# A change to a kernel

A Trainium2 kernel in Tile. Each change is traced through the code before it is run; then its result is given, and at the end why.

## The inputs

From the reference program:

~~~python
D_MODEL = 1024
BATCH = 1
SEQ = 2048
DEPTH = 1
DEC_BATCH = 8
DEC_SEQ = 1
PAST_LEN = 16384
PAGE_SIZE = 128
EPS = 1e-6
D_LRU = D_MODEL
LRU_BLOCKS = 8
LRU_BW = D_LRU // LRU_BLOCKS
LRU_C = 8.0
CONV_W = 4
GLA_HEADS = 4
GLA_DV = D_MODEL // GLA_HEADS
GLA_DK = GLA_DV // 2
GLA_RANK = 16
GLA_TAU = 16.0
GLA_CHUNK = 64
D_GLA = GLA_HEADS * GLA_DV
D_MIX = D_LRU + D_GLA
IN_SIZES = (D_LRU, D_LRU, GLA_HEADS * GLA_DK, GLA_HEADS * GLA_DK, D_GLA, GLA_RANK, D_GLA)
D_IN = sum(IN_SIZES)
SPLITS = [int(s) for s in np.cumsum(IN_SIZES)[:-1]]
kernel_name = "hymba_rglru_gla_adaln_step"
_drawn_inputs = setup_inputs
def setup_inputs(seed: int = 0) -> dict:
    key = jax.random.key(seed)
    ks = jax.random.split(key, 24)
    nrm = lambda k, s, sc: jax.random.normal(k, s, jnp.float32) * sc
    u = jax.random.uniform(ks[14], (DEPTH, D_LRU), jnp.float32, 0.9, 0.999)
    s = u ** (1.0 / LRU_C)
    lru_lambda = jnp.log(s) - jnp.log1p(-s)
    return {
        "x_prompt": nrm(ks[0], (BATCH, SEQ, D_MODEL), 1.0),
        "x_sample": nrm(ks[1], (DEC_BATCH, DEC_SEQ, D_MODEL), 1.0),
        "state_lru_h": nrm(ks[2], (DEPTH, DEC_BATCH, D_LRU), 0.5),
        "state_lru_conv": nrm(ks[3], (DEPTH, DEC_BATCH, CONV_W - 1, D_LRU), 1.0),
        "state_gla": nrm(ks[4], (DEPTH, DEC_BATCH, GLA_HEADS, GLA_DK, GLA_DV), 1.0),
        "c_prompt": nrm(ks[5], (BATCH, D_MODEL), 1.0),
        "c_sample": nrm(ks[6], (DEC_BATCH, D_MODEL), 1.0),
        "g_norm": 1.0 + nrm(ks[7], (DEPTH, D_MODEL), 0.02),
        "w_ada": nrm(ks[8], (DEPTH, D_MODEL, 3 * D_MODEL), 0.5 * D_MODEL ** -0.5),
        "b_ada": nrm(ks[9], (DEPTH, 3 * D_MODEL), 0.02),
        "w_in": nrm(ks[10], (DEPTH, D_MODEL, D_IN), D_MODEL ** -0.5),
        "conv_w": nrm(ks[11], (DEPTH, CONV_W, D_LRU), CONV_W ** -0.5),
        "conv_b": nrm(ks[12], (DEPTH, D_LRU), 0.02),
        "w_gate_x": nrm(ks[13], (DEPTH, LRU_BLOCKS, LRU_BW, LRU_BW), LRU_BW ** -0.5),
        "b_gate_x": nrm(ks[15], (DEPTH, D_LRU), 0.02),
        "w_gate_a": nrm(ks[16], (DEPTH, LRU_BLOCKS, LRU_BW, LRU_BW), LRU_BW ** -0.5),
        "b_gate_a": nrm(ks[17], (DEPTH, D_LRU), 0.02),
        "lru_lambda": lru_lambda,
        "w_gla_g2": nrm(ks[18], (DEPTH, GLA_RANK, GLA_HEADS * GLA_DK), GLA_RANK ** -0.5),
        "b_gla_g2": nrm(ks[19], (DEPTH, GLA_HEADS * GLA_DK), 0.02),
        "g_gla_norm": 1.0 + nrm(ks[20], (DEPTH, GLA_HEADS, GLA_DV), 0.02),
        "w_out": nrm(ks[21], (DEPTH, D_MIX, D_MODEL), D_MIX ** -0.5),
        "g_final": 1.0 + nrm(ks[22], (D_MODEL,), 0.02),
    }
def setup_inputs(seed=0):
    import zlib
    import numpy as np
    out = dict(_drawn_inputs(seed))
    spreads = {}
    factors = {'b_gate_x': 8.0, 'b_gate_a': 8.0, 'b_gla_g2': 5.926, 'g_gla_norm': 8.0, 'g_final': 2.796}
    for name, (base, spread) in spreads.items():
        noise = np.random.default_rng([zlib.crc32(name.encode()), seed]).standard_normal(out[name].shape)
        drawn = base * np.exp(spread * noise) if base else spread * noise
        out[name] = __import__('jax').numpy.asarray(drawn.astype(out[name].dtype))
    for name, factor in factors.items():
        out[name] = (out[name] * factor).astype(out[name].dtype)
    return out
~~~

## The kernel

This version passes the check below. Parts that the changes do not touch are left out, as marked.

~~~python
import heapq
from contextlib import ExitStack, contextmanager
import concourse.bass as bass
import concourse.tile as tile
from concourse import mybir
from concourse._compat import with_exitstack
F32 = mybir.dt.float32
F32R = mybir.dt.float32r
I32 = mybir.dt.int32
AF = mybir.ActivationFunctionType
OP = mybir.AluOpType
P = 128
D = 1024
KT = D // P
T = 2048
TH = T // 2
NS = 8
# ... lines 18 to 28 left out
SEGS = ((0, 512), (512, 512))
# ... lines 30 to 40 left out
def hybrid_kernel(ctx, tc, i, o):
    nc = tc.nc
    V, S, G, PE, SP = nc.vector, nc.scalar, nc.gpsimd, nc.tensor, nc.sync
    const = ctx.enter_context(tc.tile_pool(name="const", bufs=1))
    dpool = ctx.enter_context(tc.tile_pool(name="dpool", bufs=1, space=bass.MemoryType.DRAM))
    psum = ctx.enter_context(tc.tile_pool(name="psum", bufs=1, space=bass.MemoryType.PSUM))
    def acc():
        return psum.tile([P, 512], F32, tag="acc", name="acc", bufs=4)
    def tps():
        return psum.tile([P, 512], F32, tag="tp", name="tp", bufs=2)
# ... lines 51 to 56 left out
    od = [dpool.tile([8, P, TH], F32, tag=f"od{n}", name="od") for n in range(2)]
# ... lines 58 to 63 left out
    cp = p1.enter_context(tc.tile_pool(name="cp", bufs=1))
# ... lines 65 to 67 left out
    wp = xp = None
    def open_wp():
        nonlocal wp, xp
        wp = wpx.enter_context(tc.tile_pool(name="wp", bufs=2, reuse_waits="tile"))
# ... lines 72 to 74 left out
            wp.tile([P, 1088], F32, tag="wr", name="place")
        xp = wpx.enter_context(tc.tile_pool(name="xp", bufs=2, reuse_waits="tile"))
        for _ in range(2):
            xp.tile([P, TH + NS], F32, tag="xt", name="place")
# ... lines 79 to 81 left out
    V.tensor_scalar(ident, jp, 0.0, None, op0=OP.is_equal)
# ... lines 83 to 98 left out
    sc = cp.tile([P, KT, 32], F32, tag="sc", name="sc")
# ... lines 100 to 105 left out
    lc2 = cp.tile([P, KT], F32, name="lc2")
    lc4 = cp.tile([P, KT], F32, name="lc4")
# ... lines 108 to 112 left out
    last = {}
    @contextmanager
    def in_order(sp=False):
        traced = nc.cur_bb.bb.instructions
        before = {id(x) for x in traced}
        yield
        for x in list(traced):
            if id(x) in before or x.engine == SP.engine and not sp:
                continue
            if x.engine in last:
                tc.add_manual_dep(x, last[x.engine].name, mybir.DependencyInfo(
                    mybir.DependencyClass.NoSync, mybir.DependencyReason.DATA), reason="in_order")
            last[x.engine] = x
    def rsqrt(pool, out, ss, n, rows, scale):
# ... lines 127 to 129 left out
        V.tensor_scalar(x, ss, scale, EPS, op0=OP.mult, op1=OP.add)
        V.tensor_scalar(t.bitcast(I32), x.bitcast(I32), 1, None, op0=OP.logical_shift_right)
# ... lines 132 to 136 left out
    gls = hnp.tile([P, TH + NS], F32R, name="gls")
    for c in (0, 512, TH + NS - 512):
# ... lines 139 to 156 left out
        def tile(self, shape, dtype, tag=None, name=None, bufs=1):
            key = tag or name
            n = 1
            for m in shape[1:]:
                n *= m
            size = n // 2 if dtype == mybir.dt.bfloat16 else n
            if key not in self.tags:
                own = []
                for _ in range(bufs):
                    k = next(k for k, u in enumerate(self.used) if u + size <= 4096)
                    own.append((k, self.used[k]))
                    self.used[k] += (size + 7) // 8 * 8
                self.tags[key] = [own, 0, size]
            e = self.tags[key]
            assert size <= e[2], (key, size, e)
            k, a = e[0][e[1] % len(e[0])]
            e[1] += 1
            t = self.places[k][:shape[0], a:a + size]
            if dtype != F32R:
                t = t.bitcast(dtype)
            if len(shape) > 2:
                names = "abcdef"[:len(shape) - 1]
                t = t.rearrange(f"p ({' '.join(names)}) -> p {' '.join(names)}", **dict(zip(names, shape[1:])))
            return t
# ... lines 181 to 204 left out
    def apply(pt, t0, k, m, low=True):
# ... lines 206 to 208 left out
        for j, kt in enumerate(k):
            S.activation(f[:, j * w:(j + 1) * w], pt[:, j * w:(j + 1) * w], AF.Identity,
                         scale=Gm[:, kt, 8:9], bias=Sh[:, kt, 8:9])
# ... lines 212 to 219 left out
    def apply_first(pt, k, split):
        split(1)
        f = xp.tile([P, 512], F32, tag="f512", name="hnf").rearrange("p (k t) -> p k t", t=256)
        for j, kt in enumerate(k):
            y = pt[:, j * 256:(j + 1) * 256]
            S.activation(part(0, kt, slice(0, 256)), y, AF.Identity, scale=Gm[:, kt, 8:9], bias=Sh[:, kt, 8:9])
# ... lines 226 to 231 left out
    zsam = cp.tile([P, 24, NS], F32, name="zsam")
# ... lines 233 to 238 left out
    def sample_cols(raw, n, dst, tmp, bank, units=0.5):
# ... lines 240 to 244 left out
        def turn():
# ... lines 246 to 248 left out
            for a, (d, scale) in enumerate(dst):
                V.tensor_scalar(d, po[:, a * NS:(a + 1) * NS], scale, None, op0=OP.mult)
# ... lines 251 to 262 left out
            raw = wp.tile([P, 1088], F32, tag="wr", name="wr")[:, :nk * n].rearrange("p (k n) -> p k n", n=n)
# ... lines 264 to 287 left out
        raw = wp.tile([P, 1088], F32, tag="wr", name="wr")[:, :nk * n].rearrange("p (k n) -> p k n", n=n)
# ... lines 289 to 345 left out
    def constants():
# ... lines 347 to 352 left out
        S.activation(la, la, AF.Exp, scale=-1.0)
        S.activation(la, la, AF.Ln, bias=1.0)
        V.tensor_scalar(lb, vecT[:, :, R_LAM], 0.0, None, op0=OP.min)
        V.tensor_tensor(la, lb, la, op=OP.subtract)
        V.tensor_scalar(lc2, la, 4.0, None, op0=OP.mult)
        V.tensor_scalar(lc4, la, -2.0, None, op0=OP.mult)
# ... lines 359 to 366 left out
        V.tensor_tensor(g2r, g2r, g2h.bitcast(F32), op=OP.subtract)
# ... lines 368 to 375 left out
    with tc.tile_pool(name="ada", bufs=1, side="right") as ap:
# ... lines 377 to 403 left out
        xt45 = [xp.tile([P, TH + NS], F32, tag="xt", name="xt")[:, :D] for t in range(2)]
# ... lines 405 to 439 left out
        with in_order():
# ... lines 441 to 446 left out
            S.activation(s9, pc, AF.Tanh, scale=0.5)
# ... lines 448 to 480 left out
    def first_head():
# ... lines 482 to 544 left out
        with tc.issue_after(last[V.engine]), tc.issue_after(last[S.engine]):
# ... lines 546 to 567 left out
    def spill(y, ct, half, c0, q=S):
        t0 = (half * TH + c0) // P
        q.dma_start(mixd[t0:t0 + 4, :, ct].rearrange("t p c -> p t c"), y.rearrange("p (t c) -> p t c", c=P))
    def behind(q):
        return tc.issue_after(next(x for x in reversed(list(nc.cur_bb.bb.instructions)) if x.engine == q.engine))
    pend = []
    clock = [0, 0]
    def after(units, fn, gla=False):
        clock[1] += 1
        heapq.heappush(pend, (clock[0] + units, clock[1], fn, gla))
# ... lines 578 to 610 left out
    def low_dma(out, src):
        with behind(SP):
            SP.dma_start(out, src)
    def out_weights(hp, then):
        def begin(q):
            g = hp.tile([P, 2, 256], F32, tag="g", name="g")
            bt = hp.tile([P, 2, 256], F32, tag="p", name="bt")
            with behind(SP):
# ... lines 619 to 627 left out
        def load(s):
            q, f, m = where(s)
            r = hp.tile([P, 2, 2, 256], F32, tag="r", name="r", bufs=2)
            with behind(SP):
# ... lines 632 to 635 left out
        def step(s, r, g):
# ... lines 637 to 640 left out
            last = s % 8 == 7
            ahead = None if last else load(s + 1)
            def split(n, x):
# ... lines 644 to 646 left out
                after(0.5, lambda: low_dma(wd2[n, :, :, m, c], p.bitcast(F32)))
            def store():
                for x, k in ((r.rearrange("p a b n -> p (a b) n"), 0), (t, 4)):
                    n = x.shape[1] - f
                    low_dma(wd[f, k:k + n, :, m, c].rearrange("k p n -> p k n"), x[:, :n])
# ... lines 652 to 661 left out
            if not last:
# ... lines 663 to 666 left out
    def low_rank(src, r, t0, pool=None):
# ... lines 668 to 673 left out
        def turn48():
            if t0 == TH:
# ... lines 676 to 681 left out
            if q == 3 or t0 == TH:
# ... lines 683 to 685 left out
    def sample_values(h, w, n):
# ... lines 687 to 700 left out
        if n > DV:
            r = slice(96, 96 + NS)
            return low_rank(ps[r, DV - 3 * n4:n4], r, TH)
# ... lines 704 to 734 left out
    def decay(h, c0, n):
# ... lines 736 to 741 left out
        S.activation(e, ps, AF.Abs, bias=b2)
        V.tensor_scalar(xb, ps, b2, 0.0, op0=OP.add, op1=OP.min)
        S.activation(e, e, AF.Exp, scale=-1.0)
        S.activation(e, e, AF.Ln, bias=1.0)
        V.tensor_tensor(xb, xb, e, op=OP.subtract)
        return xb
    def gla_decay(half, h, s, begin=None, b=None):
        c0, n = SEGS[s]
# ... lines 750 to 765 left out
        S.activation(f[:, :1 + nch], f[:, :1 + nch], AF.Exp, scale=1.0 / 16)
        V.tensor_tensor(b3, b3, mid[:, :nch, None].to_broadcast([P, nch, P]), op=OP.subtract)
        e2 = gp.tile([P, 512], F32, tag="e", name="e", bufs=2)
        S.activation(e2[:, :npr], b[:, :npr], AF.Exp, scale=-1.0 / 16)
        S.activation(b[:, :npr], b[:, :npr], AF.Exp, scale=1.0 / 16)
        return b, e2, f
    def gla_qk(h, s, wq, wk, dec, pk=None, pq=None):
        c0, n = SEGS[s]
# ... lines 774 to 776 left out
        V.tensor_tensor(e2, pk, e2, op=OP.mult)
# ... lines 778 to 786 left out
    def sample_decay(h):
        smp = gp.tile([P, NS], F32, tag="smp", name="smp", bufs=2)
        S.activation(smp, decay(h, TH, NS), AF.Exp, scale=1.0 / 16)
        return smp
    def gla_start(half, h, s, prep):
        qi, ki, f = prep
        c0, n = SEGS[s]
# ... lines 794 to 810 left out
        on = xp.tile([P, TH + NS], F32, tag="xt", name="on")[:, :TH].rearrange("p (c n) -> p c n", n=DV)
# ... lines 812 to 815 left out
    def gla_chunk(half, h, s, c, prep, run, v):
        qi, _, f = prep
        kT, on, ss = run
# ... lines 819 to 821 left out
        tt = SEGS[s][0] // P + c
# ... lines 823 to 839 left out
        _, on, ss = run
# ... lines 841 to 845 left out
    def sample_state(h, smp, b0, st, done, more):
        if b0 == 0:
            st[:] = [cp.tile([P, NS, 32], F32, tag="sc", name="qm"), gp.tile([P, DV], F32, tag="os", name="os")]
# ... lines 849 to 854 left out
        def update():
            with behind(S), behind(V):
                for n in range(4):
                    b = b0 + n
                    V.tensor_copy(qm[:, b, b:b + 1], qks[:, 0, h, b:b + 1])
                    S.activation(s0[:, n], s0[:, n], AF.Copy, scale=smp[:, b:b + 1])
# ... lines 861 to 873 left out
        V.tensor_tensor(os_, os_, po, op=OP.add)
# ... lines 875 to 887 left out
    def silu(z, src):
        S.activation(z, src, AF.Tanh, scale=0.5)
        V.scalar_tensor_tensor(z, z, 1.0, src, op0=OP.add, op1=OP.mult)
    def sample_heads(k):
# ... lines 892 to 894 left out
        def sampled():
# ... lines 896 to 899 left out
            for dt in range(2):
                ct = 2 * h + dt
                V.scalar_tensor_tensor(mixs[:, 8 + ct], pt[:, dt * NS:(dt + 1) * NS], gsc[:, ct:ct + 1],
                                       zsam[:, ct], op0=OP.mult, op1=OP.mult)
# ... lines 904 to 906 left out
    def gla_head(half, h, k, wv=None, w=None):
# ... lines 908 to 919 left out
        prep, zs = {}, {}
        step = 0.5
        def chunks(s, c):
# ... lines 923 to 937 left out
            elif half == 1 and not final:
                after(1.5, lambda: low_dma(o[4][0, 0, h], St[h]))
        def keep(s):
            def done(ct, dt, pt):
                ob = gp.tile([P, 512], F32, tag="ob", name="ob", bufs=half + 1)
                S.activation(ob, pt, AF.Copy, scale=gsc[:, ct:ct + 1])
                S.dma_start(od[half][ct, :, SEGS[s][0]:SEGS[s][0] + 512], ob)
            return done
        def gate(s):
            def done(ct, dt, pt):
                z = zs[s, dt]
                V.scalar_tensor_tensor(z, pt, gsc[:, ct:ct + 1], z, op0=OP.mult, op1=OP.mult)
                spill(z, 8 + ct, half, SEGS[s][0])
# ... lines 951 to 957 left out
        if not wv:
            if h == HEADS[0]:
                pk = project(wk, *SEGS[0])
# ... lines 961 to 975 left out
        if wv:
            modulate_samples(st, xsr)
            with tc.issue_after(last[V.engine]), tc.issue_after(last[S.engine]):
                constants()
        if final:
            wz = [weights(ZG + (2 * h + dt) * P, P) for dt in range(2)]
            z = [gp.tile([P, 2, 512], F32, tag=tag, name="z", bufs=2) for tag in ("vh", "vl")]
            for dt in range(2):
                for s in range(2):
                    silu(z[dt][:, s], project(wz[dt], *SEGS[s]))
                    zs[s, dt] = z[dt][:, s]
                    if half == 0 and s == 0:
                        tmp = gp.tile([P, P], F32, tag="kvt", name="tmp")
                        sample_cols(lambda kt: wz[dt][2][:, kt], P, [(zsam[:, 2 * h + dt], 1.0)], tmp, tps)
# ... lines 990 to 1001 left out
    def second_rows(sc, then):
        def load(p):
            x = [sc.tile([P, D], F32, tag=f"x{j}") for j in range(2)]
            for j in range(2):
                t0 = TH + (p + 4 * j) * P
# ... lines 1007 to 1011 left out
        def step(p, x, k):
            pt = turn(x, (k, k + 4))
            f = sc.tile([P, 4, P], F32, tag="f", bufs=2)
            for m in range(2):
                S.activation(f[:, 2 * m:2 * m + 2], pt[:, m * 256:(m + 1) * 256].rearrange("p (j t) -> p j t", j=2),
                             AF.Identity, scale=Gm[:, k + 4 * m, 8:9], bias=Sh[:, k + 4 * m, 8:9])
# ... lines 1018 to 1038 left out
    def sums(pool, then):
        def two():
            return [pool.tile([P, 512], F32, tag=tag, name=tag, bufs=2) for tag in ("f", "s")]
        def one(k):
# ... lines 1043 to 1046 left out
            def split():
                for op, x in ((S1, s1), (S2, s2)):
                    t = place[op]
                    with behind(S), behind(V):
# ... lines 1051 to 1067 left out
    tw = lp = None
    sx = ExitStack()
    def open_s():
        nonlocal tw, lp
# ... lines 1072 to 1082 left out
        lp = sx.enter_context(tc.tile_pool(name="lp", bufs=1, reuse_waits="tile"))
        for _ in range(4):
            lp.tile([P, 512], F32, tag="zs", name="place", bufs=4)
        lp.tile([P, 4, P], F32, tag="t2", name="place")
        for tag in ("xh", "xl"):
            lp.tile([P, 512], F32R, tag=tag, name="place")
        for tag in ("tx", "tg", "a"):
            lp.tile([P, TH], F32, tag=tag, name="place")
        for _ in range(2):
            lp.tile([P, TH], F32, tag="cv", name="place", bufs=2)
        lp.tile([P, 512 + 4], F32, tag="xa", name="place")
        lp.tile([P, 1], F32, tag="one", name="place")
# ... lines 1095 to 1097 left out
        return psum.tile([P, 512], F32, tag=("kv", "o")[banks[0]], name="gps", bufs=1)
    class Couple:
# ... lines 1100 to 1119 left out
        def slot(self, q):
            self.w[q] = tw.tile([P, 2, 4, P], F32R, tag=f"op{turns[1] % 7}", name="op")
            turns[1] += 1
            return self.w[q]
        def prepare(self, q):
            if self.src is not None:
                SP.dma_start(self.slot(q).bitcast(F32), self.src[q])
                return
            r = self.raw
            b11, b12, b21, b22 = [r[:, 4 * k:4 * k + 4, b] for k in range(2) for b in range(2)]
            def split(q, x):
                w = self.w[q]
                S.copy(w[:, 0], x)
                V.tensor_tensor(w[:, 1], x, w[:, 0].bitcast(F32), op=OP.subtract)
                if self.keep is not None:
                    after(1.5, lambda: SP.dma_start(self.keep[q], w.bitcast(F32)))
            if q == B11:
                self.slot(q)
                split(q, b11)
                if self.half == 0:
                    tmp = am.rearrange("p c t -> p (c t)")
                    if turns[3]:
                        turns[3] = 0
                        tmp = lp.tile([P, 512 + 4], F32, tag="xa", name="tmp")
                    sample_cols(lambda kt: r[:, kt].rearrange("p b n -> p (b n)"), 2 * P,
                                [(zsam[:, n], 1.0) for n in self.sam], tmp, gps)
                t = self.t2 = lp.tile([P, 4, P], F32, tag="t2", name="t2")
                G.tensor_tensor(b11, b12, b11, op=OP.subtract)
                G.tensor_tensor(t, b22, b11, op=OP.subtract)
                G.tensor_tensor(b12, b22, b12, op=OP.subtract)
            elif q == T2:
                self.slot(q)
                split(q, self.t2)
            elif q == T1:
                self.slot(q)
                split(q, b11)
                G.tensor_tensor(b11, b21, self.t2, op=OP.subtract)
            else:
                self.slot(q)
                split(q, {B21: b21, T3: b12, B22: b22, T4: b11}[q])
        keep = None
        def begin(self):
            pass
        def product(self, q):
            if q == 0:
                self.x = acc()
            elif q == 1:
                self.begin()
                self.y = tps()
            elif q == 2:
                self.zz = acc()
            ps = getattr(self, ("x", "y", "zz", "x", "y", "zz", "y")[q])
            t, w = place[q], self.w[q]
            for k in range(4):
                for u, v in ((0, 0), (0, 1), (1, 0)):
                    PE.matmul(ps, w[:, u, k], t[:, v, k], start=q < 3 and (k, u, v) == (0, 0, 0),
                              stop=(k, u) == (3, 1), skip_group_check=True)
            if q == 0:
                self.p1 = tw.tile([P, 512], F32, tag="p1", name="p1")
                S.copy(self.p1, self.x)
            elif q == 1:
                V.tensor_tensor(self.y, self.y, self.p1, op=OP.add)
            elif q == 2:
                self.p5 = tw.tile([P, 512], F32, tag="p5", name="p5")
                S.copy(self.p5, self.zz)
                V.tensor_tensor(self.zz, self.y, self.p5, op=OP.add)
            elif q == 3:
                self.block(0, 0, self.x)
            elif q == 4:
                V.tensor_tensor(self.x, self.y, self.p5, op=OP.add)
                self.block(1, 1, self.x)
            elif q == 5:
                self.block(0, 1, self.zz)
            else:
                self.block(1, 0, self.y)
        def zs(self):
            return lp.tile([P, 512], F32, tag="zs", name="zs", bufs=4)
    o_places = [gls[:, :512].bitcast(F32), gls[:, 512:TH].bitcast(F32), am.rearrange("p c t -> p (c t)")]
    class Zg(Couple):
        def __init__(self, half, h):
# ... lines 1200 to 1211 stand in the diff
            c0 = SEGS[s][0]
            V.tensor_tensor(z, z, self.o[((0, 0), (1, 1), (0, 1), (1, 0)).index((s, dt))], op=OP.mult)
            spill(z, 8 + 2 * self.h + dt, self.half, c0)
    smp_lru = {}
    class Lru(Couple):
        def __init__(self, half, j):
            super().__init__(half, (XA + j * P, ZA + j * P), (16 + j, 8 + j))
            self.j, self.res = j, []
            if half == 0:
                self.keep = wtd[j]
            else:
                self.src = wtd[j]
        def begin(self):
            wg = (amh, aml)[turns[2] % 2].rearrange("p (u g) n -> p u g n", u=2)
            turns[2] += 1
            self.wgh, self.wgl = wg[:, 0], wg[:, 1]
            low_dma(wg.bitcast(F32), gated_w[:, self.j])
        def t_(self, tag):
            return lp.tile([P, TH], F32, tag=tag, name=tag)
        def block(self, s, n, src):
            if n == 1:
                z = self.zs()
                silu(z, src)
                after(2, lambda: self.out(s, z))
            else:
                self.conv(s, src)
                after((2.5, 2)[s], lambda: self.gates(s))
        def conv(self, s, src):
            j = self.j
            if s == 0:
                self.cv = lp.tile([P, TH], F32, tag="cv", name="cv", bufs=2)
                self.xa = lp.tile([P, 512 + 4], F32, tag="xa", name="xa")
                if self.half == 0:
                    V.memset(self.xa[:, :3], 0.0)
                else:
                    V.tensor_copy(self.xa[:, :3], xac[:, j])
            else:
                V.tensor_copy(self.xa[:, :3], self.xa[:, 512:515])
            xa, cv = self.xa, self.cv[:, SEGS[s][0]:SEGS[s][0] + 512]
            cw = [vecT[:, j, R_CW + k:R_CW + k + 1] for k in range(4)]
            S.copy(xa[:, 3:515], src)
            S.activation(cv, src, AF.Identity, scale=cw[3], bias=vecT[:, j, R_CB:R_CB + 1])
            for k in range(3):
                V.scalar_tensor_tensor(cv, xa[:, k:k + 512], cw[k], cv, op0=OP.mult, op1=OP.add)
            if s == 1:
                V.tensor_copy(xac[:, j] if self.half == 0 else stT[:, j, 0:3], xa[:, 512:515])
            self.xh, self.xl = [lp.tile([P, 512], F32R, tag=tag, name=tag) for tag in ("xh", "xl")]
            S.copy(self.xh, cv)
            V.tensor_tensor(self.xl, cv, self.xh.bitcast(F32), op=OP.subtract)
        def gates(self, s):
            j, cv, xh, xl, wgh, wgl = self.j, self.cv, self.xh, self.xl, self.wgh, self.wgl
            if s == 0:
                self.tx, self.tg = self.t_("tx"), self.t_("tg")
            tx, tg = self.tx, self.tg
            c = slice(SEGS[s][0], SEGS[s][0] + 512)
            for g, (out, bias) in enumerate(((tx, hbx), (tg, hba))):
                ps = gps()
                PE.matmul(ps, wgh[:, g], xh, start=True, stop=False)
                PE.matmul(ps, wgh[:, g], xl, start=False, stop=False)
                PE.matmul(ps, wgl[:, g], xh, start=False, stop=True)
                S.activation(out[:, c], ps, AF.Tanh, bias=bias[:, j:j + 1], scale=0.5)
            if s == 0:
                return
            if self.half == 1:
                sample_gates(self)
            a = self.t_("a")
            S.activation(a, tg, AF.Exp, bias=lc2[:, j:j + 1], scale=lc2[:, j:j + 1])
            S.activation(tg, tg, AF.Tanh, bias=lc4[:, j:j + 1], scale=lc4[:, j:j + 1])
            S.activation(tg, tg, AF.Sqrt, scale=0.25)
            one = lp.tile([P, 1], F32, tag="one", name="one")
            S.activation(one, tg[:, :1], AF.Tanh)
            V.scalar_tensor_tensor(tx, tx, 1.0, cv, op0=OP.add, op1=OP.mult)
            V.scalar_tensor_tensor(tg, a, 1.0, tg, op0=OP.add, op1=OP.mult)
            V.tensor_tensor(tx, tx, tg, op=OP.mult)
            h = tg
            V.tensor_tensor_scan(h, a, tx, 0.0 if self.half == 0 else hc[:, j:j + 1], op0=OP.mult, op1=OP.add)
            V.tensor_copy(hc[:, j:j + 1] if self.half == 0 else stT[:, j, 3:4], h[:, TH - 1:TH])
            self.res.append(h)
        def out(self, s, z):
            if not self.res:
                after(0.5, lambda: self.out(s, z))
                return
            c0 = SEGS[s][0]
            V.scalar_tensor_tensor(z, self.res[0][:, c0:c0 + 512], 0.5, z, op0=OP.mult, op1=OP.mult)
            spill(z, self.j, self.half, c0)
    def wide(x):
        return x.to_broadcast([P, KT, NS])
    def samples_conv():
        x = smp_lru
        f = fs.rearrange("p k n -> p (k n)")
        def small(n):
            return f[:, n * 64:n * 64 + 64]
        def grid(y):
            return y.rearrange("p (k n) -> p k n", n=NS)
        xa = zsam[:, 16:24]
        x["cv"], x["t"], x["a"], x["b"] = [grid(small(n)) for n in range(4)]
        x["h"], x["l"] = [grid(g2s[:, n * 64:n * 64 + 64]) for n in range(2)]
        cs = vecT[:, :, R_CONV:R_CONV + 24].rearrange("p j (b k) -> p j b k", k=3)
        V.tensor_tensor(x["cv"], xa, wide(vecT[:, :, R_CW + 3:R_CW + 4]), op=OP.mult)
        V.tensor_tensor(x["cv"], x["cv"], wide(vecT[:, :, R_CB:R_CB + 1]), op=OP.add)
        for k in range(3):
            V.tensor_tensor(x["t"], cs[:, :, :, k], wide(vecT[:, :, R_CW + k:R_CW + k + 1]), op=OP.mult)
            V.tensor_tensor(x["cv"], x["cv"], x["t"], op=OP.add)
        V.tensor_copy(x["h"], x["cv"])
        V.tensor_tensor(x["l"], x["cv"], x["h"].bitcast(F32), op=OP.subtract)
        V.tensor_copy(stT[:, :, 4:12], xa)
        x["n"] = 0
    def sample_gates(t):
        x, j = smp_lru, t.j
        for g, bias in enumerate((hbx, hba)):
            ps = gps()[:, :NS]
            PE.matmul(ps, t.wgh[:, g], x["h"][:, j], start=True, stop=False)
            PE.matmul(ps, t.wgh[:, g], x["l"][:, j], start=False, stop=False)
            PE.matmul(ps, t.wgl[:, g], x["h"][:, j], start=False, stop=True)
            S.activation((zsam[:, 16:24], x["t"])[g][:, j], ps, AF.Tanh, bias=bias[:, j:j + 1], scale=0.5)
        x["n"] += 1
        if x["n"] == KT:
            after(2, samples_lru)
    def samples_lru():
# ... lines 1331 to 1342 stand in the diff
        V.tensor_tensor(a, a, vecT[:, :, R_H0:R_H0 + NS], op=OP.mult)
        V.tensor_tensor(a, a, tx, op=OP.add)
        V.tensor_copy(stT[:, :, 12:20], a)
        V.scalar_tensor_tensor(tg, tg, 1.0, zsam[:, 8:16], op0=OP.add, op1=OP.mult)
        V.scalar_tensor_tensor(mixs[:, :8], a, 0.5, tg, op0=OP.mult, op1=OP.mult)
    def gate_weights(r):
        both = rtp.tile([P, 4 * D // 2], F32, tag="rt", name="gwr")
        raw = both[:, :512].rearrange("p (j g n) -> p j g n", j=2, g=2)
        wg = both[:, 512:1536].bitcast(F32R).rearrange("p (j u g n) -> p j u g n", j=2, u=2, g=2)
        j = slice(2 * r, 2 * r + 2)
        with behind(SP):
            SP.dma_start(raw[:, :, 0], i["w_gate_x"][0, j].rearrange("j d e -> d j e"))
            SP.dma_start(raw[:, :, 1], i["w_gate_a"][0, j].rearrange("j d e -> d j e"))
        def split():
            with behind(S), behind(V):
                S.copy(wg[:, :, 0], raw)
                V.tensor_tensor(wg[:, :, 1], raw, wg[:, :, 0].bitcast(F32), op=OP.subtract)
            after(1.5, lambda: low_dma(gated_w[:, j], wg.bitcast(F32)))
            after(2, (lambda: gate_weights(r + 1)) if r < 3 else first_raw)
        after(2, split)
    def low_op(*a):
        with behind(SP):
            split = load_op(*a)
# ... lines 1366 to 1371 stand in the diff
            if m + 1 < n:
                uses.append((m + 1, 0))
            uses += [(m, 4), (m, 5)]
            if m + 1 < n:
                uses.append((m + 1, 1))
            uses.append((m, 6))
        def prepare(u):
            if u < len(uses):
                m, q = uses[u]
                if q == 0 and m + 1 < n:
                    cs[m + 1].load_raw()
                cs[m].prepare(q)
        cs[0].load_raw()
        for u in range(lead):
            prepare(u)
        for u, (m, q) in enumerate(uses):
            cs[m].product(q)
            if (m, q) in at:
                at[m, q]()
            prepare(u + lead)
            tick(0.5)
    lru0 = [Lru(0, j) for j in range(KT)]
    def first_raw():
        with behind(SP):
            lru0[0].load_raw(rtp.tile([P, KT, 2, P], F32, tag="rt", name="raw"))
    for k, h in enumerate(HEADS):
        gla_head(0, h, k, wv0 if k == 0 else None)
        if k == 0:
            after(4, lambda: gate_weights(0))
            sc2 = Scratch(6)
            left = [lambda: second_rows(sc2, lambda: load_op(0, S3, sd[0])()), lambda: None]
            sums(sc2, lambda: left.pop()())
            ada_gate(sc2, lambda: left.pop()())
    flush()
    gpx.close()
    wpx.close()
    open_s()
    couples(lru0[:3] + [Zg(0, 3)] + lru0[3:] + [Zg(0, 0), Zg(0, 1)], at={(0, 0): lambda: low_op(0, S4, sd[1])})
    flush()
    G.memset(am, 0.0)
    sx.close()
    rtx.close()
    open_wp()
    open_gp()
    for op, n in ((A11, 0), (A12, 2)):
        load_op(1, op, fd[n])()
    w = value_weights(HEADS[0])
    with behind(SP):
        for op, n in ((A21, 1), (A22, 3)):
            load_op(1, op, fd[n])
    def late_split(op, ks):
        with behind(V), behind(S):
            split_op(op, ks)
    for n, op in enumerate((A21, A22)):
        for m in range(2):
            after(0.5 + 0.5 * (n + n * m), lambda op=op, m=m: late_split(op, (2 * m, 2 * m + 2)))
    z = gp.tile([P, 8, NS], F32, tag="smz", name="smz")
    def samples_silu():
        with behind(V), behind(S):
            S.activation(z, zsam[:, :8], AF.Tanh, scale=0.5)
            V.scalar_tensor_tensor(zsam[:, :8], z, 1.0, zsam[:, :8], op0=OP.add, op1=OP.mult)
    after(5, samples_silu)
    after(0.5, lambda: out_weights(Scratch(6), lambda: low_op(1, S1, fd[4])))
    scs.append(Scratch(3))
    for k, h in enumerate(HEADS):
        gla_head(1, h, k, w=w if k == 0 else None)
        if k == 1:
            low_op(1, S2, fd[5])
    flush()
    samples_conv()
    gpx.close()
    wpx.close()
    open_rt()
    open_s()
    turns[0] = 1
    couples([Lru(1, 0), Lru(1, 1), Zg(1, 3), Lru(1, 2), Lru(1, 3), Lru(1, 4), Lru(1, 5), Lru(1, 6), Lru(1, 7), Zg(1, 0), Zg(1, 1)], at={(0, 0): lambda: low_op(1, S3, fd[6]), (0, 1): lambda: low_op(1, S4, fd[7]),
                                                (0, 6): lambda: low_dma(o[4][0, 0, HEADS[3]], St[HEADS[3]])})
    flush()
    sx.close()
    rtx.close()
# ... lines 1452 to 1478 left out
    class Pair:
# ... lines 1480 to 1492 left out
        def hi(self, q):
            if q in self.s:
                self.new(q)
            hi_part(self.a[q][1], src=self.s.get(q))
        def lower(self, q):
            lo_part(self.a[q][1], src=self.s.get(q))
# ... lines 1499 to 1613 left out
    def inverse_root(sm, ss, m, n, b=None):
        v, y, t = [sm[:m, 4 + 4 * k:4 + 4 * k + n] for k in range(3)]
        if b is None:
            V.tensor_scalar(v, ss, 1.0 / D, EPS, op0=OP.mult, op1=OP.add)
            S.activation(y, v, AF.Sqrt)
        else:
            S.activation(y, ss, AF.Sqrt, scale=1.0 / D, bias=b)
            V.scalar_tensor_tensor(v, ss, 1.0 / D, b, op0=OP.mult, op1=OP.add)
        V.reciprocal(y, y)
        V.tensor_tensor(t, y, y, op=OP.mult)
        V.scalar_tensor_tensor(t, t, -0.5, v, op0=OP.mult, op1=OP.mult)
        V.scalar_tensor_tensor(y, t, 1.5, y, op0=OP.add, op1=OP.mult)
        return y
    def last_rows(x, before):
# ... lines 1628 to 1643 left out
        V.scalar_tensor_tensor(z[0], z[0], y, gfin, op0=OP.mult, op1=OP.mult)
# ... lines 1645 to 1653 left out
        S.activation(u[:, c[2]], u[:, c[2]], AF.Copy, scale=y)
# ... lines 1655 to 1792 left out
        V.tensor_tensor(x.s[S3], x.s[S3], x.a21, op=OP.subtract)
    def first_s4(x):
        V.tensor_tensor(x.stage(S4, x.n), x.lo(A12), x.lo(A22), op=OP.subtract)
    def first_s4_end(x):
        V.tensor_tensor(x.s[S4], x.s[S4], x.s[S3], op=OP.add)
# ... lines 1798 to 1851 left out
    before = None
    with in_order(True):
        first_loads()
        for g, group in enumerate([pairs[:2]] + [[x] for x in pairs[2:]]):
            for k in range(7):
# ... lines 1857 to 1863 left out
                for f in work.get((g, k), ()):
# ... lines 1865 to 1887 left out
~~~

## The check

Each version is built for the chip and then run in the instruction-level simulator with its race detector on. The run must end, and the outputs must be finite and agree with the reference within bounds. A version can fail by a data race, a semaphore race, a deadlock, NaN or inf, wrong values, a read of memory that it has not written, or a refusal by the build. The simulator fills memory that was never written with NaN and refuses most reads of bytes that still belong to an earlier tile. Tile gives a tile its slot at its first write; tiles of one tag take their slots in the order in which the code first writes them, while other ready work may be reordered; a deadlock over slots is found when the kernel is built.

## Change 1, to the kernel above

~~~diff
--- before.py
+++ after.py
@@ -1200,12 +1200,22 @@
             super().__init__(half, [ZG + (2 * h + dt) * P for dt in range(2)], (2 * h, 2 * h + 1))
             self.h, self.o = h, []
         def product(self, q):
-            if 1 <= q < 3 or q == 5:
-                for n in {1: (0, 1), 2: (2,), 5: (3,)}[q]:
-                    s, dt = ((0, 0), (1, 1), (0, 1), (1, 0))[n]
+            if self.last:
+                if q == 1:
+                    for tag in ("tx", "a"):
+                        t = lp.tile([P, TH], F32, tag=tag, name="o")
+                        self.o += [t[:, :512], t[:, 512:]]
+                    for n in range(4):
+                        self.load_o(n)
+            else:
+                for n in {1: (0, 1), 2: (2,), 5: (3,)}.get(q, ()):
                     self.o.append(o_places[n] if n < 3 else lp.tile([P, 512], F32R, tag="xh", name="o4").bitcast(F32))
-                    low_dma(self.o[n], od[self.half][2 * self.h + dt, :, SEGS[s][0]:SEGS[s][0] + 512])
+                    self.load_o(n)
             super().product(q)
+        last = False
+        def load_o(self, n):
+            s, dt = ((0, 0), (1, 1), (0, 1), (1, 0))[n]
+            low_dma(self.o[n], od[self.half][2 * self.h + dt, :, SEGS[s][0]:SEGS[s][0] + 512])
         def block(self, s, dt, src):
             z = self.zs()
             silu(z, src)
@@ -1331,12 +1341,21 @@
         x = smp_lru
         tx, tg, cv = zsam[:, 16:24], x["t"], x["cv"]
         a, b = x["a"], x["b"]
-        V.scalar_tensor_tensor(a, tg, 1.0, wide(lc2[:, :, None]), op0=OP.add, op1=OP.mult)
-        V.scalar_tensor_tensor(b, tg, 1.0, wide(lc4[:, :, None]), op0=OP.add, op1=OP.mult)
-        S.activation(a, a, AF.Exp)
-        S.activation(b, b, AF.Tanh)
-        S.activation(tg, zsam[:, 8:16], AF.Tanh, scale=0.5)
-        S.activation(b, b, AF.Sqrt, scale=0.25)
+        with behind(S), behind(V):
+            V.scalar_tensor_tensor(a, tg, 1.0, wide(lc2[:, :, None]), op0=OP.add, op1=OP.mult)
+            V.scalar_tensor_tensor(b, tg, 1.0, wide(lc4[:, :, None]), op0=OP.add, op1=OP.mult)
+            S.activation(a, a, AF.Exp)
+            S.activation(b, b, AF.Tanh)
+            S.activation(tg, zsam[:, 8:16], AF.Tanh, scale=0.5)
+            S.activation(b, b, AF.Sqrt, scale=0.25)
+        after(1, samples_lru_end)
+    def samples_lru_end():
+        x = smp_lru
+        tx, tg, cv = zsam[:, 16:24], x["t"], x["cv"]
+        a, b = x["a"], x["b"]
+        with behind(V):
+            samples_lru_mix(tx, tg, cv, a, b)
+    def samples_lru_mix(tx, tg, cv, a, b):
         V.scalar_tensor_tensor(tx, tx, 1.0, cv, op0=OP.add, op1=OP.mult)
         V.scalar_tensor_tensor(b, a, 1.0, b, op0=OP.add, op1=OP.mult)
         V.tensor_tensor(tx, tx, b, op=OP.mult)
@@ -1366,6 +1385,7 @@
         after(1, split)
     def couples(cs, lead=5, at={}):
         n = len(cs)
+        cs[-1].last = True
         uses = [(0, 0), (0, 1)]
         for m in range(n):
             uses += [(m, 2), (m, 3)]
~~~

### Trace

1. The hunks in order.
- `Zg.product`: for an instance with `self.last` true, all four o loads are issued at q = 1, into two new `lp` tiles of tags "tx" and "a" (`[P, 1024]` F32, halves of 512 columns). Other instances keep `o_places` and tag "xh". `load_o` holds the DMA.
- `samples_lru`: the first six instructions go under `behind(S), behind(V)`. The rest move to `samples_lru_end`, queued with `after(1, ...)`, and to `samples_lru_mix`. Buffers: zsam, fs parts a, b, t, cv, stT, mixs.
- `couples`: `cs[-1].last = True`.

2. Names. `last = False` in the class body could be suspected of hiding the closure dict `last = {}`. Class scope is not visible inside methods, and `product` reads `self.last`. `cs[-1]` is `Zg(0, 1)` in the first call and `Zg(1, 1)` in the second, so the flag is only ever set on a Zg, after its `__init__`. `{...}.get(q, ())` returns an empty tuple for q = 0, 3, 4 and 6, as the former `if` did. This closes on the printed lines.

3. Mapping of o. For the last Zg, `self.o += [t[:, :512], t[:, 512:]]` runs for "tx" and then "a". So o[0] is tx 0..511, o[1] tx 512..1023, o[2] a 0..511 and o[3] a 512..1023. `load_o(n)` uses `((0, 0), (1, 1), (0, 1), (1, 0))[n]`, and the block reads `self.o[(...).index((s, dt))]` with the same tuple. The source is `od[half][2 * h + dt, :, ...+512]`, 512 columns, and the destination is 512 columns of F32. Shapes and dtypes agree, with no cast on the SP queue. Each half is wholly written before its block reads it, so no NaN remains there.

4. Order of products. With n = 11 the tail of `uses` is (8,6), (9,2), (9,3), (10,0), (9,4), (9,5), (10,1), (9,6), (10,2), (10,3), (10,4), (10,5), (10,6). The o loads stand at (10,1). The reads are at (10,3) for o[0], (10,4) for block (1,1), o[1], (10,5) for block (0,1), o[2], and (10,6) for block (1,0), o[3]. All loads precede their reads in code.

5. Question: does an Lru write "tx" or "a" in code after the o tiles take those tags? With one slot each, that could deadlock. Index 8 is the last Lru in both halves (half 0: three, Zg 3, five; half 1: two, Zg 3, six). Its `gates(0)` is queued at (8,3) for 2.5 units and `gates(1)` at (8,6) for 2. Let the clock at (8,6) be c. The ticks then give c+0.5 after (8,6), c+1 after (9,2), c+1.5 after (9,3) and c+2 after (10,0). `gates(1)` thus falls due at the tick of (10,0), with two more ticks, (9,4) and (9,5), before (10,1). `self.t_("tx")` occurred in `gates(0)` and `self.t_("a")` in `gates(1)`, both before the o tiles. The body of `tick` is left out; a due-by-clock reading of the heap is what `after` prints, and there is a margin of one unit.

6. Question: is anything of Lru 8 still reading those slots afterwards? `a` is read by `tg = (a+1)*tg` and by the scan. `tx` is read by the scan. All sit in `gates(1)` before `self.res.append(h)`, and `h = tg`. The delayed `out` reads `self.res[0]`, which is tag "tg", a tag that the change avoids. So the old tiles end with the scan, and the DMA's first write waits on that release through Tile's semaphores. No early overwrite follows.

7. Question: can the SP queue, held by these four DMAs until the scan, block something the scan needs? The scan needs the Tanh outputs, which need `wgh`/`wgl`, loaded by `low_dma` at (8,1), long before. `behind(SP)` keeps each of these o DMAs after the SP instruction traced last before it. Weights for Zg 10 come from raw, whose load is called when (9,0) is prepared. In half 1 the Lru operand loads from `wtd[j]` are also earlier, since the last Lru is index 8. Every dependence points back to earlier code, so no cycle is formed.

8. Places that the last Zg no longer uses. gls and `am` now hold o only for the earlier Zgs, with fewer writers. "xh" is still taken by Zg 9 at (9,5), after Lru 8's conv and its `gates(1)`. `G.memset(am, 0.0)` after the flush has its last o reader in Zg 9, and the tile's access history orders it. After `sx.close()` the space of `lp` is reused; the o reads are traced before the close, in (10,6) at the latest.

9. Space: "tx" and "a" were already `[P, TH]` F32 slots in `open_s`, so nothing grows.

10. `samples_lru`. It is queued by `sample_gates` of the eighth Lru at the tick of (10,0) for 2 units, so it is due around (9,6); `samples_lru_end` follows 1 unit later, around (10,3). Even if late, `flush()` after `couples` must empty nested entries, since `out` already requeues itself. stT and mixs are written before the code past that flush reads them.

11. Data between the two halves. a, b, t and cv live in fs and tx in zsam[:, 16:24]. The printed lines running in that unit (Zg blocks, spills, operand splits) touch neither. Half 1's Zg does no `sample_cols`, because of `if self.half == 0`. The second part takes a fresh `x = smp_lru` and the same views. Each S result (a, b, tg) is read by V later, and Tile tracks that read-after-write.

12. `behind(S)` and `behind(V)` add NoSync edges only from earlier instructions to later ones on the same engine. Two nested contexts, one per engine, give no backward edge. Moreover the mix contains only V instructions, so `behind(V)` alone covers it. No operand changed, so engine legality stands.

13. PSUM: the hunks touch no bank. The six S/V instructions and the mix read SBUF alone, and the o loads go from DRAM to SBUF, which suits the Trainium skill's statement (PSUM) that DMA cannot reach PSUM.

14. Weighing. No fault was found. The riskiest new access is the DMA into "tx" and "a" at (10,1), closed by `h = tg` with the scan as the last reader, and by `gates(1)` falling due at (10,0). The remaining doubt is the unprinted `tick`: a later `gates(1)` would turn this into a slot deadlock. The forecast is that the version should pass.

Verdict before the run: it passes the check (chance of passing: 86 in 100).

### Result

The version passed the check.

## Why change 1 passed

A near version deadlocked:

~~~text
DeadlockException: Deadlock detected!
Tile qm_7480 (needed by I-7482, InstMemset from kernel.py::849) is waiting for a slot of tag 'sc' of pool 'cp' (bufs=1); all of that tag's slots are held by qm_7031.
Tile o_6027 (needed by I-6029, InstDMACopy from kernel.py::613) is waiting for a slot of tag 'tx' of pool 'lp' (bufs=1); all of that tag's slots are held by tx_5949.
Tile zs_6203 (needed by I-6204, InstActivation from kernel.py::889) is waiting for a slot of tag 'zs' (without tag= or offset=, a tile's tag is its name) of pool 'lp' (bufs=4); all of that tag's slots are held by zs_5886, zs_5905, zs_6149, zs_6185.
[cut]
~~~

From that version to this one:

~~~diff
--- before.py
+++ after.py
@@ -1202,5 +1202,5 @@
         def product(self, q):
             if self.last:
-                if q == 0:
+                if q == 1:
                     for tag in ("tx", "a"):
                         t = lp.tile([P, TH], F32, tag=tag, name="o")
~~~

The weakest place is where the last `Zg` takes tags "tx" and "a" while `Lru` index 8 still needs them. The rule, stated under "The check", is that tiles of one tag are first written in code order; "tx" and "a" have one slot each.

`gates(1)` is queued at (8,6) for 2 units. The 0.5 ticks after (8,6), (9,2), (9,3) and (10,0) make it due at the tick of (10,0). With `if q == 1:` the o loads come at (10,1), so `a = self.t_("a")` and the scan precede them in code. The o DMAs then wait only on earlier work.

With `q == 0` the loads run inside `product` of (10,0), before that tick. The o tile of "tx" waits for `tx_5949`, which `gates(1)` must still finish. The o tile of "a" is ahead of the `Lru`'s own "a", which `gates(1)` writes, and its DMA is put behind the "tx" DMA by `behind(SP)`: a cycle. The message shows the first link: `o_6027`, needed by the DMA `I-6029`, waits on tag 'tx' held by `tx_5949`. The "a" link is likely, since the message is cut; the full 'zs' tag and the waiting `qm_7480` are likely consequences.

On a chip. No chip run of this version is shown, and a pass in the simulator leaves that open.

The trace in hindsight. Step 5 decided it: it placed `gates(1)` at the tick of (10,0), two ticks before the loads at (10,1). The recount agrees, as do `gates(0)` at the tick of (9,1) and index 8 as the last `Lru` in both halves. Step 6 adds the scan as the last reader.



Step 5 rested on the left-out `tick`. The pass shows that the order at (10,1) works, and the near version's deadlock at (10,0) fits the computed due time, which settles the doubt named in step 14. Step 10's reading that `flush()` drains nested entries also rested on left-out lines; the pass supports it.

To carry over. When a tile is moved onto a single-slot tag that a delayed callback also uses, count the clock ticks to confirm that the callback's last first-write and its reads of that tag are issued before the new tile's first write.
